# A change to a kernel

A Trainium2 kernel in raw Bass. Each change is traced through the code before it is run; then its result is given, and at the end why.

## The inputs

From the reference program:

~~~python
D_MODEL = 2048
BATCH = 1
SEQ = 512
DEPTH = 1
HEAD_DIM = 128
DN_HEADS = 6
DIL_HEADS = 4
NSA_HEADS = 6
DN_WIDTH = DN_HEADS * HEAD_DIM
DIL_WIDTH = DIL_HEADS * HEAD_DIM
NSA_WIDTH = NSA_HEADS * HEAD_DIM
MIX_WIDTH = DN_WIDTH + DIL_WIDTH + NSA_WIDTH
DN_CONV = 4
DN_CHUNK = 64
DT_MIN = 1e-3
DT_MAX = 1e-1
DIL_PATTERNS = ((128, 1), (512, 4), (2048, 16))
NSA_KV_GROUPS = 2
NSA_Q_PER_KV = NSA_HEADS // NSA_KV_GROUPS
CMP_LEN = 32
CMP_STRIDE = 16
CMP_HIDDEN = 256
SLC_BLOCK = 64
SLC_TOPK = 16
SLC_LOCAL = 2
SLC_Q_BLOCK = 32
WIN = 512
NSA_KV_COLS = 3 * 2 * NSA_KV_GROUPS * HEAD_DIM
NSA_GATE_COLS = 3 * NSA_HEADS
IN_COLS = 3 * DN_WIDTH + DN_WIDTH + 2 * DN_HEADS + 3 * DIL_WIDTH + NSA_WIDTH + NSA_KV_COLS + NSA_GATE_COLS
REL_BUCKETS = 32
REL_MAX_DIST = 2048
N_BIAS_HEADS = DIL_HEADS + NSA_HEADS
D_FF = 5632
FFN_CONV = 3
Q_BLOCK = 128
EPS = 1e-6
NEG = -1e30
kernel_name = 'hybrid_deltanet_dilated_nsa_convffn'
_drawn_inputs = setup_inputs
def setup_inputs(seed: int = 0) -> dict:
    key = jax.random.key(seed)
    ks = jax.random.split(key, 17)
    f32 = jnp.float32
    L = DEPTH
    def nrm(k, shape, scale):
        return jax.random.normal(k, shape, f32) * scale
    dt = jnp.exp(jax.random.uniform(ks[5], (L, DN_HEADS), f32, minval=math.log(DT_MIN), maxval=math.log(DT_MAX)))
    return {
        'x': nrm(ks[0], (BATCH, SEQ, D_MODEL), 1.0),
        'norm1_g': 1.0 + nrm(ks[1], (L, D_MODEL), 0.02),
        'w_in': nrm(ks[2], (L, D_MODEL, IN_COLS), D_MODEL ** -0.5),
        'dn_conv': nrm(ks[3], (L, DN_CONV, 3 * DN_WIDTH), DN_CONV ** -0.5),
        'dn_a_log': jnp.log(jax.random.uniform(ks[4], (L, DN_HEADS), f32, minval=1.0, maxval=16.0)),
        'dn_dt_bias': dt + jnp.log(-jnp.expm1(-dt)),
        'dn_norm_g': 1.0 + nrm(ks[6], (L, HEAD_DIM), 0.02),
        'cmp_pos': nrm(ks[7], (L, 2, CMP_LEN, HEAD_DIM), 0.02),
        'cmp_w1': nrm(ks[8], (L, 2, CMP_LEN * HEAD_DIM, CMP_HIDDEN), (CMP_LEN * HEAD_DIM) ** -0.5),
        'cmp_w2': nrm(ks[9], (L, 2, CMP_HIDDEN, HEAD_DIM), CMP_HIDDEN ** -0.5),
        'w_out': nrm(ks[10], (L, MIX_WIDTH, D_MODEL), MIX_WIDTH ** -0.5),
        'norm2_g': 1.0 + nrm(ks[11], (L, D_MODEL), 0.02),
        'ffn_up': nrm(ks[12], (L, D_MODEL, 2 * D_FF), D_MODEL ** -0.5),
        'ffn_conv': nrm(ks[13], (L, FFN_CONV, 2 * D_FF), FFN_CONV ** -0.5),
        'ffn_down': nrm(ks[14], (L, D_FF, D_MODEL), D_FF ** -0.5),
        'rel_bias': nrm(ks[15], (N_BIAS_HEADS, REL_BUCKETS), 0.2),
        'final_g': 1.0 + nrm(ks[16], (D_MODEL,), 0.02),
    }
def setup_inputs(seed=0):
    import zlib
    import numpy as np
    out = dict(_drawn_inputs(seed))
    spreads = {}
    factors = {'norm1_g': 4.112,
     'dn_norm_g': 7.334,
     'cmp_pos': 64.0,
     'norm2_g': 12.345,
     'final_g': 8.441,
     'rel_bias': 4.345}
    for name, (base, spread) in spreads.items():
        noise = np.random.default_rng([zlib.crc32(name.encode()), seed]).standard_normal(out[name].shape)
        drawn = base * np.exp(spread * noise) if base else spread * noise
        out[name] = jnp.asarray(drawn.astype(out[name].dtype))
    for name, factor in factors.items():
        out[name] = (out[name] * factor).astype(out[name].dtype)
    return out
~~~

## The kernel

This version passes the check below. Parts that the changes do not touch are left out, as marked.

~~~python
import math
from contextlib import ExitStack, contextmanager
from itertools import islice
import numpy as np
import concourse.bass as bass
from concourse import mybir
F32 = mybir.dt.float32
F32R = mybir.dt.float32r
ALU = mybir.AluOpType
ACT = mybir.ActivationFunctionType
AX = mybir.AxisListType
P = 128
SEQ = 512
D_MODEL = 2048
HD = 128
TB = SEQ // P
KT = D_MODEL // P
# ... lines 18 to 22 left out
FT = D_FF // P
GT = 4
N_GROUP = FT // GT
CMP_LEN, CMP_STRIDE, CMP_HID = 32, 16, 256
N_CMP = (SEQ - CMP_LEN) // CMP_STRIDE + 1
# ... lines 28 to 32 left out
QW = 512
# ... lines 34 to 36 left out
YLEN = 1024
# ... lines 38 to 43 left out
N_CST = K_LV + len(LEVELS)
# ... lines 45 to 50 left out
    def at(self, k=0, div=1, scale=1):
        v = scale * ((self.n + k) // div)
        return v if self.reg is None else self.reg * (scale * self.per // div) + v
    def enter(self, reg, per):
        self.reg, self.per, self.first = reg, per, self.n
# ... lines 56 to 68 left out
def program(nc, t):
    with ExitStack() as ctx:
        def sem(name):
            return ctx.enter_context(nc.semaphore(name))
        def sb(c, name, shape, dt=F32):
            return c.enter_context(nc.sbuf_tensor(name, shape, dt))
        h_at = -(-nc.sbuf_base // 128) * 128
# ... lines 76 to 81 left out
        cst = sb(ctx, "cst", [P, N_CST, P])
        eps_t = sb(ctx, "eps_t", [P, 1])
        one_t = sb(ctx, "one_t", [P, 1])
        bank = [ctx.enter_context(nc.psum_tensor(f"bank{i}", [P, QW], F32)) for i in range(8)]
        PB, W = bank[:4], bank[4:]
        ident, ones = cst[:, K_ID, :], cst[:, K_ONE, :]
        ob = [sb(ctx, f"head_out{g}", [P, SEQ]) for g in range(NSA_G)]
        mix_d = nc.dram_tensor("mix_scratch", (KT, P, SEQ), F32).ap()
        row_d = nc.dram_tensor("bias_row", (DIL_H + NSA_H, YLEN), F32)
        rows_d = nc.dram_tensor("bias_rows", (DIL_H + NSA_H, P, YLEN), F32)
# ... lines 92 to 99 left out
        def load_unit(sp):
# ... lines 101 to 104 left out
            src = t["weights"][u, :, :] if sp_u.reg is None else t["weights"][bass.ds(u, 1), :, :]
            if sp_u.reg is not None:
                src = src.rearrange("u p n -> p (u n)")
# ... lines 108 to 139 left out
        dve_chain, act_chain = sem("dve_chain"), sem("act_chain")
# ... lines 141 to 146 left out
        def link(dve, ins):
            step(ins)
            settle(dve)
# ... lines 150 to 157 left out
        def project(pe, pb, kt, tiles=None):
# ... lines 159 to 169 left out
        def filler(pe, units, before=None, first=0, done=0):
# ... lines 171 to 184 left out
        def spread_bias(sp, heads):
            sp.wait_ge(stored, STORED2)
            for h in heads:
                src = bass.AP(tensor=row_d, offset=h * YLEN, ap=[[0, P], [1, YLEN]])
                sp.dma_start(rows_d.ap()[h, :, :], src).then_inc(rows_in, 16)
        def load_table(sp, tab, heads, width):
            sp.wait_ge(rows_in, 16 * (DIL_H + NSA_H))
            for i, h in enumerate(heads):
                src = bass.AP(tensor=rows_d, offset=h * P * YLEN + P - 1, ap=[[YLEN - 1, P], [1, width]])
# ... lines 194 to 297 left out
        with ExitStack() as c2, nc.Block() as block:
# ... lines 299 to 305 left out
            ssq, rms = sb(c2, "dn_ssq", [P, TB]), sb(c2, "dn_rms", [P, TB])
# ... lines 307 to 346 left out
            def cumulate_pe(pe):
                pe.wait_ge(g_ok, 1)
                flat = gr[:].rearrange("p h b -> p (h b)")
# ... lines 350 to 367 left out
            def small_act(act):
# ... lines 369 to 372 left out
                astep(nc.scalar.activation(eb[:], sk[:, :, 0:DN_H].rearrange("p b h -> p h b"), ACT.Exp,
                                           scale=-1.0))
                astep(nc.scalar.activation(gate[:], sk[:, :, 2 * DN_H:].rearrange("p b c -> p c b"), ACT.Exp,
                                           scale=-1.0))
# ... lines 377 to 450 left out
                    m = nc.tensor.transpose(W[0][:, b * P:(b + 1) * P], B["A"][:, b * P:(b + 1) * P], ident)
# ... lines 452 to 459 left out
                        m = nc.tensor.transpose(W[3][:, c], B["T"][:, c], ident)
# ... lines 461 to 466 left out
                        m = nc.tensor.matmul(W[0][:, c], LT[:, lv, c], B["T"][:, c], start=True, stop=True)
# ... lines 468 to 534 left out
            def conv_steps(dve, h):
                link(dve, nc.vector.tensor_copy(cw[:], of_head(cwa, h)))
                for i, n in enumerate(("qp", "kp", "vp")):
# ... lines 538 to 545 left out
                    for k in (1, 2, 3):
                        settle(dve)
                        ins = nc.vector.scalar_tensor_tensor(
# ... lines 549 to 593 left out
            def scale_q(dve, h, part):
                if part < 2:
                    half = slice(part * SEQ // 2, (part + 1) * SEQ // 2)
# ... lines 597 to 631 left out
                link(dve, nc.vector.tensor_tensor(B["A"][:], W[2][:], B["D"][:], ALU.mult))
                nc.vector.tensor_tensor(v3(B["A"][:]), v3(B["A"][:]), bc(hp[:, C_BETA, :], P), ALU.mult)\
                    .then_inc(a_v, 1)
                dve.wait_ge(a_v, h + 1)
                link(dve, nc.vector.tensor_tensor(v3(B["T"][:]), v3(B["A"][:]), c3b(K_M1), ALU.mult))
                nc.vector.tensor_tensor(v3(B["T"][:]), c3b(K_ID), v3(B["T"][:]), ALU.subtract).then_inc(t_v, 1)
# ... lines 638 to 654 left out
                        nc.vector.tensor_tensor(B["T"][:], B["T"][:], W[2][:], ALU.subtract).then_inc(t_v, 1)
# ... lines 656 to 774 left out
        def attend_pe(pe, n, k, q, v, lg, PT, out, start, stop, fill, fills, after=None):
# ... lines 776 to 938 left out
        with ExitStack() as c4, nc.Block() as block:
# ... lines 940 to 949 left out
            pos = sb(c4, "cmp_pos", [P, 2, CMP_LEN])
# ... lines 951 to 987 left out
            def nsa_pe(pe, r, last):
# ... lines 989 to 996 left out
                def group(i):
                    return i // 2, i % 2
# ... lines 999 to 1089 left out
            def take_q(dve, r):
                for g in range(NSA_G):
# ... lines 1092 to 1094 left out
                    src = gate[:, c0:c0 + 3, :] if isinstance(c0, int) else gate[:, bass.ds(c0, 3), :]
                    step(nc.vector.tensor_copy(gs[:, 3 * g:3 * g + 3, :], src))
                settle(dve)
            def nsa_dve(dve, r, last):
# ... lines 1099 to 1110 left out
                for g in range(NSA_G):
                    dve.wait_ge(c_s, 2 * r + g + 1)
                    for b in range(TB):
                        a = TW_DIL - P - P * b + CMP_LEN - 1
                        ins = nc.vector.tensor_tensor(lc[:, g, b, :], W[g][:, b * N_CMP:(b + 1) * N_CMP],
# ... lines 1116 to 1241 left out
            def _(act):
# ... lines 1243 to 1254 left out
                for i in range(2):
                    split_hi(act, W1Q)
                    act.wait_ge(q_used, Q_CMP + W1Q * (i + 1))
                    nc.scalar.activation(hm[i][:], PB[2 + i][0:NC2, 0:CMP_HID], ACT.Gelu_apprx_tanh).then_inc(cm_a, 1)
# ... lines 1259 to 1263 left out
            def _(dve):
# ... lines 1265 to 1269 left out
                def blocks(i):
                    for g in range(NSA_G):
                        for a in range(2):
                            src = lg[:, 2 * i + g, CMP_STRIDE * a:CMP_STRIDE * (a + N_CMP)]\
                                .rearrange("p (c l) -> p c l", l=CMP_STRIDE)
                            dst = cb[:, CMP_STRIDE * a:CMP_STRIDE * (a + 1), g * N_CMP:(g + 1) * N_CMP]\
                                .rearrange("p l c -> p c l")
                            pp = pos[:, i, None, CMP_STRIDE * a:CMP_STRIDE * (a + 1)].to_broadcast([P, N_CMP, CMP_STRIDE])
                            ins = nc.vector.tensor_tensor(dst, src, pp, ALU.add)
# ... lines 1279 to 1282 left out
                def blocks_lo(i):
                    dve.wait_ge(cb_a, i + 1)
                    nc.vector.tensor_tensor(cb_lo[i], cb, cb_hi[i].bitcast(F32), ALU.subtract).then_inc(cb_l, 1)
                    dve.wait_ge(cb_l, i + 1)
                for u in range(UNITS):
                    if u in K_UNITS:
                        dve.wait_ge(q_used, Q4 - 12 + 4 * (u + 1))
                        nc.vector.tensor_tensor(KV_DST[u], PB[u % 4][:], r_row[:], ALU.mult).then_inc(kx_ev, 1)
# ... lines 1291 to 1321 left out
        CG = D_MODEL // QW
        HALF = SEQ // 2
        FAR, FARQ = 4, 4 * FFN_UNIT
        STEPQ, N_STEP = 18, CG * (N_GROUP - 1)
        c5 = ctx.enter_context(ExitStack())
        x1 = sb(c5, "x1_t", [P, KT, SEQ])
        f_hi, f_lo = sb(c5, "w_hi_far", [P, FAR, QW], F32R), sb(c5, "w_lo_far", [P, FAR, QW], F32R)
        blk = sb(c5, "w_raw_far", [P, 5, 2 * QW])
        raw_far.append(blk[:, 0:4, :].rearrange("p (s x) n -> p s (x n)", s=2))
        BX11, BX12, BX21, BX22, BD = (blk[:, i, :] for i in range(5))
        g_at = nc.sbuf_base
        g = sb(c5, "ffn_g", [P, 7, 2, SEQ], F32R)
# ... lines 1334 to 1352 stand in the diff
        Q5 = Q_HEAD + 8 * (NSA_R - 1)
        def far_hi(act, src):
            if act_q.n >= FARQ + FAR:
                act.wait_ge(q_used, act_q.at(1 - FAR))
            nc.scalar.activation(f_hi[:, act_q.n % FAR, :], src, ACT.Copy).then_inc(hi_done, 1)
            act_q.n += 1
        def far_lo(dve, src):
            dve.wait_ge(hi_done, dve_q.at(1))
            s = dve_q.n % FAR
            nc.vector.tensor_tensor(f_lo[:, s, :], src, f_hi[:, s, :].bitcast(F32), ALU.subtract).then_inc(lo_done, 1)
            dve_q.n += 1
        def unit_hi(act, n=1):
            for _ in range(n):
                act.wait_ge(raw_in[(act_q.n // 4) % 2], act_q.at(8, div=8, scale=16))
                far_hi(act, raw_quarter(act_q))
        def unit_lo(dve, n=1):
# ... lines 1369 to 1378 stand in the diff
            nc.scalar.activation(sq[:], x1[:, d, :], ACT.Square).then_inc(sq_a, 1)
        def add_square(dve, d):
            dve.wait_ge(sq_a, d + 1)
            dve.wait_ge(ss_v, d + 1)
            nc.vector.tensor_tensor(ssq[:], ssq[:], sq[:], ALU.add).then_inc(ss_v, 1)
        def residual(dve, d):
            dve.wait_ge(q_used, Q5 + (4 * (d + 1) if d > 1 else 10 + d))
            nc.vector.tensor_tensor(x1[:, d, :], x1[:, d, :], PB[d % 4][:], ALU.add).then_inc(wo_free, 1)
            dve.wait_ge(wo_free, 4 + d + 1)
        with nc.Block() as block:
            @block.sync
            def _(sp):
                for c in range(CG):
# ... lines 1392 to 1398 stand in the diff
            def _(pe):
                for u, kt in WO_FRONT[len(WO_EARLY):]:
# ... lines 1401 to 1407 left out
            def _(act):
# ... lines 1409 to 1418 left out
                act.wait_ge(g2_in, 48)
# ... lines 1420 to 1423 left out
            def _(dve):
# ... lines 1425 to 1428 left out
                nc.vector.memset(ssq[:], 0.0).then_inc(ss_v, 1)
# ... lines 1430 to 1439 left out
                dve.wait_ge(g2_in, 48)
                for d in range(H2A):
                    h2_low(dve, d)
        Q7 = Q5 + 16 * CG
        assert Q7 == FARQ
        QS = Q7 + 8 * GT
        QF = QS + STEPQ * N_STEP
        class Step:
            def __init__(self, k):
                self.k = k
            def at(self, mult, off):
                return mult * self.k + off
            def group(self):
                return self.k // CG + 1
        def g_tile(group, j):
            return g[:, 6 if j == 3 else 3 * (group % 2) + j, :, :]
# ... lines 1456 to 1461 left out
        LAST = (piece(BX11, 0), piece(BX11, 1), piece(BX12, 0), piece(BX12, 1),
                piece(BX21, 0), piece(BX21, 1), piece(BX22, 0), piece(BX22, 1),
                piece(BD, 0), piece(BD, 1), piece(BX11, 0), piece(BX11, 1),
# ... lines 1465 to 1477 stand in the diff
            SQ_SUMMED, SQ_SLOTS = KT - 4, 8
            OUT_PIECES = (*((d, d + 2) for d in range(0, KT - 2, 2)), (KT - 2, KT - 1), (KT - 1, KT))
            def fin_square(d):
                k = d % SQ_SLOTS
                return w_raw[:, k // 4, k % 4 * SEQ:(k % 4 + 1) * SEQ]
            rms_ps, rms_root, rms_ok, fin_v, out_s = (sem(f"rms_{n}") for n in "sum_ps root2 ok2 scaled out".split())
            def first_up_pe(pe):
                for u in range(2 * GT):
                    if u < 4:
                        pe.wait_ge(wo_free, 4 + KT - 4 + u + 1)
                    else:
                        pe.wait_ge(sc_v, u - 3)
                    for kt in range(KT):
                        s = pe_q.n % FAR
                        if u == 0:
                            pe.wait_ge(h2_v, kt + 1)
                        if kt % 4 == 0:
# ... lines 1495 to 1518 stand in the diff
                s = pe_q.n % FAR
                pe.wait_ge(lo_done, pe_q.at(1))
                if st.k % CG == 0:
                    pe.wait_ge(gl_v, st.at(1, kt + 1))
                x = g_tile(group, kt)
                for b in range(4):
                    if kt == 0:
                        pe.wait_ge(dn_free, st.at(4, b + 1))
                    for n, (w, part) in enumerate(((f_hi, 0), (f_lo, 0), (f_hi, 1))):
                        m = nc.tensor.matmul(W[b][:], w[:, s, b * P:(b + 1) * P], x[:, part, :],
                                             start=(kt == 0 and n == 0), stop=(kt == GT - 1 and n == 2))
                    if ends and kt == GT - 1 and b < 3:
                        m.then_inc(dn_ps, 1)
# ... lines 1532 to 1560 stand in the diff
                one = 16 * (2 if late else 1)
                two = 32 if late else 0
# ... lines 1563 to 1568 left out
                elif n == 5:
                    act.wait_ge(s_v, st.at(4, 2))
                elif n == 9:
                    act.wait_ge(in_db, st.at(32, IN0 + two + 16))
                elif n == 10:
                    act.wait_ge(s_v, st.at(4, 3))
                elif n == 12:
                    act.wait_ge(in_da, st.at(32, IN0 + two + 32))
                elif n == 13:
                    act.wait_ge(s_v, st.at(4, 4))
# ... lines 1579 to 1585 left out
            def last_hi(act, n):
                if n in LAST_READY:
                    signal, times = LAST_READY[n]
# ... lines 1589 to 1598 stand in the diff
                    return st.at(STEPQ, QS + n)
# ... lines 1600 to 1637 stand in the diff
                nc.vector.tensor_tensor(us[v], us[v], r2[:], ALU.mult).then_inc(sc_v, 1)
            def conv_up(dve, v, done, group, j):
# ... lines 1640 to 1649 stand in the diff
                dve.wait_ge(conv_v7, n + n)
                nc.vector.tensor_tensor(cg, cg, cv, ALU.mult).then_inc(prod_v, 1)
            def gate_lo(dve, n, group, j):
                dve.wait_ge(gh_a, n)
                dve.wait_ge(prod_v, n)
                x = g_tile(group, j)
                nc.vector.tensor_tensor(x[:, 1, :], cg, x[:, 0, :].bitcast(F32), ALU.subtract).then_inc(gl_v, 1)
            def down_add(dve, st, b):
                d = 4 * (st.k % CG) + b
                dve.wait_ge(q_used, st.at(STEPQ, QS + 16))
                dve.wait_ge(dn_free, st.at(4, 4 + b))
                nc.vector.tensor_tensor(x1[:, d, :], x1[:, d, :], W[b][:], ALU.add).then_inc(dn_free, 1)
            def first_sum(dve, st):
                dve.wait_ge(in_x21, st.at(16, IN0 + 16))
                dve.wait_ge(in_x22, st.at(16, IN0 + 16))
                nc.vector.tensor_tensor(BX21, BX21, BX22, ALU.add).then_inc(s_v, 1)
            def second_sum(dve, st):
                dve.wait_ge(s_v, st.at(4, 1))
                dve.wait_ge(in_x11, st.at(16, IN0 + 16))
                dve.wait_ge(lo_done, st.at(STEPQ, QS + 2))
                nc.vector.tensor_tensor(BX11, BX21, BX11, ALU.subtract).then_inc(s_v, 1)
            def fourth_sum(dve, st):
                dve.wait_ge(s_v, st.at(4, 2))
                dve.wait_ge(lo_done, st.at(STEPQ, QS + 4))
                nc.vector.tensor_tensor(BX12, BX12, BX11, ALU.subtract).then_inc(s_v, 1)
# ... lines 1675 to 1680 stand in the diff
                up, j = st.k // CG + 1, st.k % CG
                pup, pj = (up, j - 1) if j else (up - 1, GT - 1)
                prev = Step(st.k - 1)
                def add(b):
                    if before:
                        down_add(dve, prev, b)
                add(1)
                step_lo(dve, 4)
# ... lines 1689 to 1694 stand in the diff
                step_lo(dve, 6)
                step_lo(dve, 7)
# ... lines 1697 to 1702 left out
                dve.wait_ge(silu7, st.at(1, 4))
                dve.wait_ge(conv_v7, st.at(2, 8))
                nc.vector.tensor_tensor(cg, cg, cv, ALU.mult).then_inc(prod_v, 1)
# ... lines 1706 to 1712 stand in the diff
                step_lo(dve, 13)
                if not before:
                    t_low(dve, T3, 1, t3f[:, 1])
                gate_lo(dve, st.at(1, 4), pup, pj)
                step_lo(dve, 14)
# ... lines 1718 to 1734 stand in the diff
                if nxt is not None:
                    first_sum(dve, nxt)
                    step_lo(dve, 21)
                    second_sum(dve, nxt)
                else:
                    down_add(dve, st, 1)
# ... lines 1741 to 1768 stand in the diff
            @block.sync
            def _(sp):
                load_units(sp, FFN_UNIT + 2 * GT)
                src = t["ffn"]
                def load(dst, row, a, n, signal):
                    s = src[row, :, a * QW:(a + n) * QW] if isinstance(row, int) else \
                        src[bass.ds(row, 1), :, a * QW:(a + n) * QW].rearrange("u p n -> p (u n)")
                    sp.dma_start(dst, s).then_inc(signal, 16)
# ... lines 1777 to 1779 left out
                load(BX11, 0, 0, 2, in_x11)
                load(BX12, 0, 2, 2, in_x12)
# ... lines 1782 to 1794 stand in the diff
                    load(BX12, s + 1, 2, 2, in_x12)
                    split(13)
# ... lines 1797 to 1804 left out
                load(BX11, N_STEP, 10, 2, in_x11)
                sp.wait_ge(lo_done, QF + 4)
                load(BX12, N_STEP + 1, 0, 2, in_x12)
                sp.wait_ge(lo_done, QF + 6)
                load(BX21, N_STEP + 1, 2, 2, in_x21)
                for a, e in OUT_PIECES:
                    sp.wait_ge(fin_v, e)
                    sp.dma_start(t["out"][:, a:e, :], x1[:, a:e, :]).then_inc(out_s, 16)
                sp.wait_ge(out_s, 16 * len(OUT_PIECES))
            @block.tensor
            def _(pe):
                first_up_pe(pe)
                pe.wait_ge(t_lo, 6)
                for k in range(N_STEP):
                    step_pe(pe, Step(k))
                for c in range(CG):
# ... lines 1821 to 1833 stand in the diff
                    .then_inc(h2_a, 1)
            def between_act(act, j, half, n):
                if (j, half) == (0, 1):
                    t1_first(act, 2 * n)
                    t1_first(act, 2 * n + 1)
# ... lines 1839 to 1848 stand in the diff
                if (j, half) == (0, 1):
                    t1_raw(dve, 2 * n)
                    t1_raw(dve, 2 * n + 1)
                elif (j, half) == (1, 0):
                    t2_raw(dve, 2 * n)
                    t2_raw(dve, 2 * n + 1)
                elif (j, half) == (1, 1):
                    t4_raw(dve, 2 * n)
# ... lines 1857 to 1866 stand in the diff
            @block.scalar
            def _(act):
# ... lines 1869 to 1872 left out
                for j in range(GT):
                    for n in range(4):
                        unit_hi(act, 1)
                        between_act(act, j, 0, n)
# ... lines 1877 to 1883 stand in the diff
                    tap(act, 0, 0, j)
                    for n in range(4):
                        if j < GT - 1:
# ... lines 1887 to 1890 left out
                    act.wait_ge(conv_v7, 2 * j + 1)
                    nc.scalar.activation(cg, cg, ACT.Silu).then_inc(silu7, 1)
                    if j < GT - 1:
                        act.wait_ge(sc_v, 2 * j + 2)
                        tap(act, 1, 0, j)
                        act.wait_ge(prod_v, j + 1)
                        nc.scalar.activation(g_tile(0, j)[:, 0, :], cg, ACT.Copy).then_inc(gh_a, 1)
                act.wait_ge(q_used, QS)
                act.wait_ge(cp_a, 5)
                copy_out(act, uv, PB[3][:])
                act.wait_ge(h2_v, KT + 32)
                for a in range(2):
                    t_high(act, T3, a, t3f[:, a])
                for k in range(N_STEP):
                    step_act(act, Step(k))
                st = Step(N_STEP)
                act.wait_ge(sc_v, st.at(2, 8))
                tap(act, 1, N_GROUP - 1, GT - 1)
                last_hi(act, 4)
                act.wait_ge(prod_v, st.at(1, 4))
                nc.scalar.activation(g_tile(N_GROUP - 1, GT - 1)[:, 0, :], cg, ACT.Copy).then_inc(gh_a, 1)
                for n in range(5, 8):
                    last_hi(act, n)
                for d in range(KT):
# ... lines 1915 to 1917 left out
                    act.wait_ge(dn_free, 4 + 4 * N_STEP + d + 1)
                    if d >= SQ_SLOTS:
                        act.wait_ge(ss_v, KT + 1 + d - SQ_SLOTS + 1)
                    nc.scalar.activation(fin_square(d), x1[:, d, :], ACT.Square).then_inc(sq_a, 1)
                act.wait_ge(rms_ps, 2)
                nc.scalar.activation(r2[:], PB[0][:], ACT.Sqrt, bias=eps_t[:], scale=1.0 / D_MODEL).then_inc(rms_root, 1)
            def square_sum(dve, d):
                dve.wait_ge(sq_a, KT + d + 1)
                if d:
                    dve.wait_ge(ss_v, KT + 1 + d)
                    nc.vector.tensor_tensor(ssq[:], ssq[:], fin_square(d), ALU.add).then_inc(ss_v, 1)
                else:
                    nc.vector.tensor_copy(ssq[:], fin_square(d)).then_inc(ss_v, 1)
# ... lines 1931 to 1941 stand in the diff
                        between_dve(dve, j, 0, n)
                    if j == 0:
# ... lines 1944 to 1947 left out
                    nc.vector.tensor_tensor(ug, PB[2 * (j % 2)][:], r2[:], ALU.mult).then_inc(sc_v, 1)
                    conv_up(dve, 0, 2 * j + 1, 0, j)
                    if j < GT - 1:
# ... lines 1951 to 1954 left out
                        nc.vector.tensor_tensor(uv, PB[2 * (j % 2) + 1][:], r2[:], ALU.mult).then_inc(sc_v, 1)
# ... lines 1956 to 1958 left out
                    else:
                        dve.sem_inc(cp_a, 5)
                        dve.sem_inc(c_v, 1)
# ... lines 1962 to 1966 left out
                dve.wait_ge(cp_a, 6)
                dve.sem_inc(c_v, 2)
                for k in range(N_STEP):
                    step_dve(dve, Step(k), Step(k + 1) if k < N_STEP - 1 else None, k > 0)
# ... lines 1971 to 1976 stand in the diff
                far_lo(dve, LAST[4])
                gate_lo(dve, st.at(1, 4), N_GROUP - 1, GT - 1)
                for n in range(5, 8):
                    far_lo(dve, LAST[n])
                for c in range(CG):
                    if 0 < c < CG - 1:
                        for n in range(4):
                            far_lo(dve, LAST[4 * c + 4 + n])
                    for b in range(4):
                        if b < 3:
                            dve.wait_ge(dn_ps, 3 * c + b + 1)
                        else:
                            dve.wait_ge(q_used, QF + 4 * (c + 1))
                        dve.wait_ge(dn_free, 4 + 4 * N_STEP + 4 * c + b)
                        dst = x1[:, 4 * c + b, :]
                        nc.vector.tensor_tensor(dst, dst, W[b][:], ALU.add).then_inc(dn_free, 1)
                        if 0 < 4 * c + b < SQ_SUMMED:
                            square_sum(dve, 4 * c + b - 1)
                    if c == CG - 2:
# ... lines 1996 to 1999 left out
                for d in range(KT):
                    nc.vector.scalar_tensor_tensor(x1[:, d, :], x1[:, d, :], fg[:, d:d + 1], r2[:], ALU.mult, ALU.mult)\
# ... lines 2002 to 2009 left out
def constant_tiles():
# ... lines 2011 to 2020 left out
    for n, b in enumerate(LEVELS):
        out[:, K_LV + n] = level(b).T
# ... lines 2023 to 2032 left out
def stream(w_in, cmp_w1, w_out, ffn_up, ffn_down):
# ... lines 2034 to 2043 left out
        for part in range(4):
            columns(w_in, part * dn_w + h * HD)
    for h in range(DIL_H):
        for part in range(3):
# ... lines 2048 to 2082 left out
    last = np.concatenate(units[len(ups):], axis=1)
# ... lines 2084 to 2111 left out
        "cst": constant_tiles(),
# ... lines 2113 to 2122 left out
~~~

## The check

Each version is built for the chip and then run in the instruction-level simulator with its race detector on. The run must end, and the outputs must be finite and agree with the reference within bounds. A version can fail by a data race, a semaphore race, a deadlock, NaN or inf, wrong values, a read of memory that it has not written, or a refusal by the build. The simulator fills memory that was never written with NaN and refuses most reads of bytes that still belong to an earlier tile.

## Change 1, to the kernel above

~~~diff
--- before.py
+++ after.py
@@ -1334,19 +1334,19 @@
         t3_at = g_at + 3 * 2 * SEQ * 4
         t3f = nc.alloc_sbuf_tensor_at("t3_raw", [P, 2, 4, HALF], F32, offset=t3_at)
         g2, fg = sb(c5, "n2_g", [P, KT]), sb(c5, "fin_g", [P, KT])
-        fw = sb(c5, "ffn_w", [P, N_GROUP, 6 * GT])
-        y = nc.alloc_sbuf_tensor_at("y_parts", [P, 7, 2, 4, SEQ], F32R, offset=h_at)
-        t1f, t2f, t4f = (nc.alloc_sbuf_tensor_at(f"t{n}_raw", [P, 2, 4, SEQ], F32, offset=h_at + 8 * 4 * HALF * pos)
+        fwg = sb(c5, "ffn_wg", [P, 2, 6 * GT])
+        p5, ones_f = sb(c5, "ffn_p5", [P, HALF]), sb(c5, "ffn_ones", [P, P])
+        y = nc.alloc_sbuf_tensor_at("y_parts", [P, 14, 4, 2, HALF], F32R, offset=h_at)
+        t1f, t2f, t4f = (nc.alloc_sbuf_tensor_at(f"t{n}_raw", [P, 2, 4, 2, HALF], F32, offset=h_at + 8 * 4 * HALF * pos)
                          for n, pos in ((1, 6), (2, 10), (4, 12)))
         Y11, Y12, Y21, Y22, T1, T2, T3, T4 = (8, 0), (9, 1), (2, 4), (3, 5), (6, 7), (10, 11), (9, 1), (12, 13)
         PAIR_AT = (8, 0, 2, 4)
         H2A = GT
         def h2(d, part):
             a = PAIR_AT[d // 4]
-            return y[:, a // 2, part, d % 4, :]
-        def y_part(pos, part, kt=None):
-            h = slice(pos % 2 * HALF, pos % 2 * HALF + HALF)
-            return y[:, pos // 2, part, :, h] if kt is None else y[:, pos // 2, part, kt, h]
+            return y[:, a:a + 2, d % 4, part, :]
+        def pair3(ap):
+            return ap.rearrange("p (a n) -> p a n", a=2)
         ssq, sq = ob
         xr_in, g2_in, wo_free, h2_a, h2_v, sq_a, ss_v = (
             sem(n) for n in ("xr_in", "n2_g_in", "wo_free", "h2_a", "h2_v", "x1_sq", "x1_ss"))
@@ -1369,10 +1369,10 @@
             for _ in range(n):
                 far_lo(dve, raw_quarter(dve_q))
         def h2_high(act, d):
-            nc.scalar.activation(h2(d, 0), x1[:, d, :], ACT.Copy, scale=g2[:, d:d + 1]).then_inc(h2_a, 1)
+            nc.scalar.activation(h2(d, 0), pair3(x1[:, d, :]), ACT.Copy, scale=g2[:, d:d + 1]).then_inc(h2_a, 1)
         def h2_low(dve, d):
             dve.wait_ge(h2_a, d + 1)
-            nc.vector.scalar_tensor_tensor(h2(d, 1), x1[:, d, :], g2[:, d:d + 1], h2(d, 0).bitcast(F32),
+            nc.vector.scalar_tensor_tensor(h2(d, 1), pair3(x1[:, d, :]), g2[:, d:d + 1], h2(d, 0).bitcast(F32),
                                            ALU.mult, ALU.subtract).then_inc(h2_v, 1)
         def square(act, d):
             act.wait_ge(ss_v, d + 1)
@@ -1392,7 +1392,7 @@
                     sp.dma_start(x1[:, 4 * c:4 * c + 4, :], t["x_t"][:, 4 * c:4 * c + 4, :]).then_inc(xr_in, 16)
                 sp.dma_start(g2[:], t["g2"]).then_inc(g2_in, 16)
                 sp.dma_start(fg[:], t["final_g"]).then_inc(g2_in, 16)
-                sp.dma_start(fw[:], t["ffn_conv"]).then_inc(g2_in, 16)
+                sp.dma_start(fwg[:], t["ffn_conv"][:, 0:2, :]).then_inc(g2_in, 16)
                 load_units(sp, FFN_UNIT)
                 load_unit(sp)
             @block.tensor
@@ -1465,13 +1465,13 @@
                 piece(BX12, 0), piece(BX12, 1), piece(BX21, 0), piece(BX21, 1))
         with ExitStack() as c7, nc.Block() as block:
             cg, cv = ob[0][:], ob[1][:]
-            flat = cst[:].rearrange("p c n -> p (c n)")
-            ug, uv, p5 = flat[:, 2 * P:6 * P], flat[:, 6 * P:10 * P], flat[:, 10 * P:12 * P]
+            flat = cst[:].rearrange("p (x c) n -> p x (c n)", c=2)
+            ug, uv, low = (cst[:, 4 * i:4 * i + 4, :].rearrange("p c n -> p (c n)") for i in range(3))
+            UG1_LOW, UV1_LOW, UV0_LOW = flat[:, 1:6:4, :], flat[:, 3:6:2, :], flat[:, 2:5:2, :]
             us = (ug, uv)
             r2 = r_row
-            fwg = sb(c7, "ffn_wg", [P, 2, 2, 3, GT])
-            (sc_v, conv_v7, tap_a, silu7, prod_v, gh_a, gl_v, dn_free, dn_ps, taps_v, s_v, cp_a, c_v, t_hi, t_lo) = (
-                sem(f"ffn_{n}") for n in ("scaled conv tap silu prod g_hi g_lo down_free down_ps taps "
+            (sc_v, conv_v7, tap_a, silu7, prod_v, gh_a, gl_v, dn_free, dn_ps, taps_in, s_v, cp_a, c_v, t_hi, t_lo) = (
+                sem(f"ffn_{n}") for n in ("scaled conv tap silu prod g_hi g_lo down_free down_ps taps_in "
                                           "sums copied corner t_hi t_lo").split())
             in_x11, in_x12, in_x21, in_x22, in_da, in_db = block_in
             IN0 = 16
@@ -1495,24 +1495,30 @@
                             pe.wait_ge(lo_done, pe_q.at(1))
                         k = slice(kt % 4 * P, (kt % 4 + 1) * P)
                         for n, (w, part) in enumerate(((f_hi, 0), (f_lo, 0), (f_hi, 1))):
-                            m = nc.tensor.matmul(PB[u % 4][:], w[:, s, k], h2(kt, part),
+                            m = nc.tensor.matmul(pair3(PB[u % 4][:]), w[:, s, k], h2(kt, part),
                                                  start=(kt == 0 and n == 0), stop=(kt == KT - 1 and n == 2))
                         if kt % 4 == 3:
                             m.then_inc(q_used, 1)
                             pe_q.n += 1
                     if u == 0:
                         pe.wait_ge(ss_v, KT + 1)
-                        nc.tensor.matmul(W[0][:], ones, ssq[:], start=True, stop=True).then_inc(rms_ps, 1)
-            def product_pe(pe, out, moving, fresh, done):
+                        nc.tensor.matmul(W[0][:], ones_f[:], ssq[:], start=True, stop=True).then_inc(rms_ps, 1)
+            def product_pe(pe, bank, moving, wide, fresh, done):
+                both, main = bank[:], bank[:, 0:HALF]
                 for half in range(2):
                     s = pe_q.n % FAR
                     pe.wait_ge(lo_done, pe_q.at(1))
                     for kt in range(4):
-                        k = slice(kt * P, (kt + 1) * P)
-                        for n, (w, part) in enumerate(((f_hi, 0), (f_lo, 0), (f_hi, 1))):
-                            m = nc.tensor.matmul(out, w[:, s, k], y_part(moving[half], part, kt),
-                                                 start=(fresh and half == 0 and kt == 0 and n == 0),
-                                                 stop=(done and half == 1 and kt == 3 and n == 2), skip_group_check=True)
+                        w_h, w_l = (w[:, s, kt * P:(kt + 1) * P] for w in (f_hi, f_lo))
+                        x = y[:, moving[half], kt]
+                        new, last = fresh and half == 0 and kt == 0, done and half == 1 and kt == 3
+                        if wide:
+                            nc.tensor.matmul(both, w_h, x.rearrange("p h n -> p (h n)"),
+                                             start=new, stop=last, skip_group_check=True)
+                        else:
+                            nc.tensor.matmul(main, w_h, x[:, 0, :], start=new, stop=False, skip_group_check=True)
+                            nc.tensor.matmul(main, w_h, x[:, 1, :], start=False, stop=False, skip_group_check=True)
+                        m = nc.tensor.matmul(main, w_l, x[:, 0, :], start=False, stop=last, skip_group_check=True)
                     m.then_inc(q_used, 1)
                     pe_q.n += 1
             def down_quarter_pe(pe, st, group, kt, ends=False):
@@ -1532,29 +1538,32 @@
                 m.then_inc(q_used, 1)
                 pe_q.n += 1
             def step_pe(pe, st):
-                A, Bk, C = PB[st.k % 2][:, 0:HALF], PB[2][:, 0:HALF], PB[3][:, 0:HALF]
+                A, Bk, C = PB[st.k % 2], PB[2], PB[3]
                 down = st.k // CG
                 pe.wait_ge(cp_a, st.at(5, 1))
-                product_pe(pe, A, Y11, True, False)
+                product_pe(pe, A, Y11, False, True, False)
                 pe.wait_ge(c_v, st.at(3, 1))
-                product_pe(pe, Bk, Y21, True, True)
+                product_pe(pe, Bk, Y21, True, True, True)
                 down_quarter_pe(pe, st, down, 0)
                 pe.wait_ge(cp_a, st.at(5, 7))
-                product_pe(pe, A, T2, False, False)
+                product_pe(pe, A, T2, True, False, False)
                 pe.wait_ge(c_v, st.at(3, 2))
-                product_pe(pe, C, T1, True, False)
+                product_pe(pe, C, T1, False, True, False)
                 down_quarter_pe(pe, st, down, 1)
                 pe.wait_ge(cp_a, st.at(5, 9))
-                product_pe(pe, C, Y22, False, True)
+                product_pe(pe, C, Y22, True, False, True)
                 down_quarter_pe(pe, st, down, 2)
                 pe.wait_ge(t_lo, 8)
                 pe.wait_ge(cp_a, st.at(5, 8))
-                product_pe(pe, A, T3, False, False)
+                product_pe(pe, A, T3, True, False, False)
                 down_quarter_pe(pe, st, down, 3)
                 pe.wait_ge(cp_a, st.at(5, 10))
-                product_pe(pe, A, T4, False, True)
+                product_pe(pe, A, T4, True, False, True)
+            def tap_of(group, v, k, j):
+                n = (v * 3 + k) * GT + j
+                return fwg[:, group % 2, n:n + 1]
             def tap(act, v, group, j):
-                nc.scalar.activation((cg, cv)[v], us[v], ACT.Copy, scale=fwg[:, group % 2, v, 2, j:j + 1]).then_inc(tap_a, 1)
+                nc.scalar.activation((cg, cv)[v], us[v], ACT.Copy, scale=tap_of(group, v, 2, j)).then_inc(tap_a, 1)
             def step_hi(act, st, j):
                 n = j % STEPQ
                 late = STEPQ if j >= STEPQ else 0
@@ -1589,10 +1598,12 @@
                     per_step = 2 if signal in (in_da, in_db) else 1
                     act.wait_ge(signal, IN0 + 16 * (per_step * N_STEP + times))
                 far_hi(act, LAST[n])
+            def halves(bank):
+                return bank[:].rearrange("p (h n) -> p h n", h=2)
             def copy_out(act, dst, src):
                 nc.scalar.activation(dst, src, ACT.Copy).then_inc(cp_a, 1)
             def step_act(act, st):
-                A, C = PB[st.k % 2][:, 0:HALF], PB[3][:, 0:HALF]
+                A, C = PB[st.k % 2], PB[3]
                 up, j = st.k // CG + 1, st.k % CG
                 pup, pj = (up, j - 1) if j else (up - 1, GT - 1)
                 def q(n):
@@ -1600,38 +1611,39 @@
                 step_hi(act, st, 4)
                 step_hi(act, st, 5)
                 act.wait_ge(q_used, q(2))
-                copy_out(act, ug[:, 0:HALF], A)
+                copy_out(act, ug[:, 0:HALF], A[:, 0:HALF])
                 step_hi(act, st, 6)
                 act.wait_ge(sc_v, st.at(2, 8))
                 tap(act, 1, pup, pj)
                 for n in (7, 8, 9, 10):
                     step_hi(act, st, n)
                 act.wait_ge(q_used, q(7))
-                copy_out(act, ug[:, HALF:], A)
+                copy_out(act, UG1_LOW, halves(A))
                 step_hi(act, st, 11)
                 step_hi(act, st, 12)
                 act.wait_ge(q_used, q(9))
                 act.wait_ge(c_v, st.at(3, 3))
-                copy_out(act, p5, C)
+                copy_out(act, p5[:], C[:, 0:HALF])
                 act.wait_ge(prod_v, st.at(1, 4))
                 nc.scalar.activation(g_tile(pup, pj)[:, 0, :], cg, ACT.Copy).then_inc(gh_a, 1)
                 for n in (13, 14, 15, 16):
                     step_hi(act, st, n)
-                if j == 0:
-                    act.wait_ge(taps_v, st.group() + 1)
+                if j == 0 and up > 1:
+                    act.wait_ge(taps_in, 16 * (up - 1))
                 act.wait_ge(sc_v, st.at(2, 9))
                 act.wait_ge(gl_v, st.at(1, 4))
                 tap(act, 0, up, j)
                 step_hi(act, st, 17)
                 step_hi(act, st, 18)
                 act.wait_ge(q_used, q(15))
-                copy_out(act, uv[:, HALF:], A)
+                act.wait_ge(c_v, st.at(3, 5))
+                copy_out(act, UV1_LOW, halves(A))
                 act.wait_ge(conv_v7, st.at(2, 9))
                 nc.scalar.activation(cg, cg, ACT.Silu).then_inc(silu7, 1)
                 for n in (19, 20, 21):
                     step_hi(act, st, n)
                 act.wait_ge(q_used, q(18))
-                copy_out(act, uv[:, 0:HALF], A)
+                copy_out(act, UV0_LOW, halves(A))
             def step_lo(dve, j):
                 far_lo(dve, SOURCES[j % STEPQ])
             def scale_up(dve, v):
@@ -1640,10 +1652,9 @@
                 dst, u = (cg, cv)[v], us[v]
                 dve.wait_ge(sc_v, done)
                 dve.wait_ge(tap_a, done)
-                taps = fwg[:, group % 2, v]
-                link(dve, nc.vector.scalar_tensor_tensor(dst[:, 1:SEQ], u[:, 0:SEQ - 1], taps[:, 1, j:j + 1],
+                link(dve, nc.vector.scalar_tensor_tensor(dst[:, 1:SEQ], u[:, 0:SEQ - 1], tap_of(group, v, 1, j),
                                                          dst[:, 1:SEQ], ALU.mult, ALU.add))
-                nc.vector.scalar_tensor_tensor(dst[:, 2:SEQ], u[:, 0:SEQ - 2], taps[:, 0, j:j + 1],
+                nc.vector.scalar_tensor_tensor(dst[:, 2:SEQ], u[:, 0:SEQ - 2], tap_of(group, v, 0, j),
                                                dst[:, 2:SEQ], ALU.mult, ALU.add).then_inc(conv_v7, 1)
             def product_gate(dve, n):
                 dve.wait_ge(silu7, n)
@@ -1675,6 +1686,8 @@
             def third_sum(dve, st):
                 dve.wait_ge(lo_done, st.at(STEPQ, QS + 9))
                 nc.vector.tensor_tensor(BX21, BX22, BX11, ALU.subtract).then_inc(s_v, 1)
+            def added(dve, dst, src):
+                link(dve, nc.vector.tensor_tensor(dst, dst, src, ALU.add))
             def corner(dve, dst, src):
                 nc.vector.tensor_tensor(dst, dst, src, ALU.add).then_inc(c_v, 1)
             def step_dve(dve, st, nxt, before=True):
@@ -1689,6 +1702,8 @@
                 add(2)
                 dve.wait_ge(cp_a, st.at(5, 6))
                 dve.wait_ge(c_v, st.at(3, 3))
+                if before:
+                    added(dve, uv, low)
                 scale_up(dve, 1)
                 step_lo(dve, 5)
                 add(3)
@@ -1706,7 +1721,8 @@
                 step_lo(dve, 11)
                 dve.wait_ge(q_used, st.at(STEPQ, QS + 4))
                 dve.wait_ge(cp_a, st.at(5, 7))
-                corner(dve, ug[:, 0:HALF], PB[2][:, 0:HALF])
+                added(dve, ug[:, 0:HALF], PB[2][:, 0:HALF])
+                corner(dve, ug[:, 0:HALF], PB[2][:, HALF:])
                 step_lo(dve, 12)
                 if not before:
                     t_low(dve, T3, 0, t3f[:, 0])
@@ -1718,17 +1734,19 @@
                 step_lo(dve, 15)
                 dve.wait_ge(q_used, st.at(STEPQ, QS + 12))
                 dve.wait_ge(cp_a, st.at(5, 8))
-                corner(dve, ug[:, HALF:], PB[3][:, 0:HALF])
+                added(dve, ug[:, HALF:], low[:, HALF:])
+                added(dve, ug[:, HALF:], PB[3][:, 0:HALF])
+                corner(dve, ug[:, HALF:], PB[3][:, HALF:])
                 dve.wait_ge(c_v, st.at(3, 5))
                 scale_up(dve, 0)
                 step_lo(dve, 16)
-                if j == 0:
-                    tap_copy(dve, st.group(), up)
+                if j == 0 and up > 1:
+                    dve.wait_ge(taps_in, 16 * (up - 1))
                 conv_up(dve, 0, st.at(2, 9), up, j)
                 step_lo(dve, 17)
                 step_lo(dve, 18)
                 dve.wait_ge(cp_a, st.at(5, 10))
-                corner(dve, uv[:, HALF:], p5)
+                corner(dve, uv[:, HALF:], p5[:])
                 step_lo(dve, 19)
                 down_add(dve, st, 0)
                 step_lo(dve, 20)
@@ -1741,28 +1759,24 @@
                     down_add(dve, st, 2)
                     step_lo(dve, 21)
                     down_add(dve, st, 3)
-            def tap_copy(dve, group, parity):
-                dst = fwg[:, parity % 2].rearrange("p v k j -> p (v k j)")
-                nc.vector.tensor_copy(dst, fw[:, group, :]).then_inc(taps_v, 1)
-                dve.wait_ge(taps_v, group + 1)
             T_ORDER = {T1: 0, T2: 1, T4: 2, T3: 3}
             def t_high(act, T, a, src):
-                nc.scalar.activation(y_part(T[a], 0), src, ACT.Copy).then_inc(t_hi, 1)
+                nc.scalar.activation(y[:, T[a], :, 0, :], src, ACT.Copy).then_inc(t_hi, 1)
             def t_low(dve, T, a, src):
                 dve.wait_ge(t_hi, 2 * T_ORDER[T] + a + 1)
-                nc.vector.tensor_tensor(y_part(T[a], 1), src, y_part(T[a], 0).bitcast(F32), ALU.subtract).then_inc(t_lo, 1)
+                nc.vector.tensor_tensor(y[:, T[a], :, 1, :], src, y[:, T[a], :, 0, :].bitcast(F32), ALU.subtract).then_inc(t_lo, 1)
             def t_raw(dve, d, col, dst, minus):
                 nc.vector.scalar_tensor_tensor(dst, x1[:, d, col:col + HALF], g2[:, d:d + 1], minus, ALU.mult, ALU.subtract)\
                     .then_inc(h2_v, 1)
             def t1_raw(dve, k):
                 dve.wait_ge(h2_a, KT + k + 1)
-                t_raw(dve, k, HALF, t1f[:, 1, k % 4, k // 4 * HALF:(k // 4 + 1) * HALF], t2f[:, 0, k % 4, k // 4 * HALF:(k // 4 + 1) * HALF])
+                t_raw(dve, k, HALF, t1f[:, k // 4, k % 4, 1, :], t2f[:, k // 4, k % 4, 0, :])
             def t2_raw(dve, k):
                 dve.wait_ge(h2_v, KT + k + 1)
-                t_raw(dve, 8 + k, HALF, t2f[:, 1, k % 4, k // 4 * HALF:(k // 4 + 1) * HALF], t1f[:, 1, k % 4, k // 4 * HALF:(k // 4 + 1) * HALF])
+                t_raw(dve, 8 + k, HALF, t2f[:, k // 4, k % 4, 1, :], t1f[:, k // 4, k % 4, 1, :])
             def t4_raw(dve, k):
                 dve.wait_ge(h2_v, KT + 8 + k + 1)
-                t_raw(dve, 8 + k, 0, t4f[:, 1, k % 4, k // 4 * HALF:(k // 4 + 1) * HALF], t2f[:, 1, k % 4, k // 4 * HALF:(k // 4 + 1) * HALF])
+                t_raw(dve, 8 + k, 0, t4f[:, k // 4, k % 4, 1, :], t2f[:, k // 4, k % 4, 1, :])
             def t3_raw(dve, k):
                 dve.wait_ge(h2_a, KT + 8 + k + 1)
                 t_raw(dve, 8 + k, HALF, t3f[:, k // 4, k % 4, :], t3f[:, k // 4, k % 4, :])
@@ -1782,13 +1796,17 @@
                 sp.wait_ge(lo_done, QS)
                 load(BX21, 0, 4, 2, in_x21)
                 load(BX22, 0, 6, 2, in_x22)
-                with sp.Fori(0, N_STEP) as s:
+                for s in range(N_STEP):
                     def split(n):
                         sp.wait_ge(lo_done, s * STEPQ + (QS + n))
                     split(5)
                     load(piece(BD, 0), s, 10, 1, in_da)
                     sp.wait_ge(s_v, s * 4 + 4)
                     load(BX11, s + 1, 0, 2, in_x11)
+                    if s % CG == 1 and s // CG + 2 < N_GROUP:
+                        group = s // CG + 2
+                        sp.wait_ge(conv_v7, 8 * (group - 1))
+                        sp.dma_start(fwg[:, group % 2, :], t["ffn_conv"][:, group, :]).then_inc(taps_in, 16)
                     split(10)
                     load(piece(BD, 1), s, 11, 1, in_db)
                     split(12)
@@ -1821,13 +1839,13 @@
                     for kt in range(GT):
                         down_quarter_pe(pe, Step(N_STEP + c), N_GROUP - 1, kt, True)
                 pe.wait_ge(ss_v, KT + 1 + SQ_SUMMED)
-                nc.tensor.matmul(PB[0][:], ones, ssq[:], start=True, stop=False)
+                nc.tensor.matmul(PB[0][:], ones_f[:], ssq[:], start=True, stop=False)
                 for d in range(SQ_SUMMED, KT):
                     pe.wait_ge(sq_a, KT + d + 1)
-                    m = nc.tensor.matmul(PB[0][:], ones, fin_square(d), start=False, stop=(d == KT - 1))
+                    m = nc.tensor.matmul(PB[0][:], ones_f[:], fin_square(d), start=False, stop=(d == KT - 1))
                 m.then_inc(rms_ps, 1)
             def t1_first(act, k):
-                nc.scalar.activation(t2f[:, 0, k % 4, k // 4 * HALF:(k // 4 + 1) * HALF], x1[:, k, 0:HALF], ACT.Copy, scale=g2[:, k:k + 1])\
+                nc.scalar.activation(t2f[:, k // 4, k % 4, 0, :], x1[:, k, 0:HALF], ACT.Copy, scale=g2[:, k:k + 1])\
                     .then_inc(h2_a, 1)
             def t3_first(act, k):
                 nc.scalar.activation(t3f[:, k // 4, k % 4, :], x1[:, k, HALF:], ACT.Copy, scale=g2[:, k:k + 1])\
@@ -1839,10 +1857,10 @@
                 elif (j, half) == (2, 0):
                     T = (T1, T2)[n // 2]
                     act.wait_ge(h2_v, KT + 24)
-                    t_high(act, T, n % 2, (t1f, t2f)[n // 2][:, 1, :, n % 2 * HALF:(n % 2 + 1) * HALF])
+                    t_high(act, T, n % 2, (t1f, t2f)[n // 2][:, n % 2, :, 1, :])
                 elif (j, half) == (2, 1):
                     if n < 2:
-                        t_high(act, T4, n, t4f[:, 1, :, n * HALF:(n + 1) * HALF])
+                        t_high(act, T4, n, t4f[:, n, :, 1, :])
                     t3_first(act, 2 * n)
                     t3_first(act, 2 * n + 1)
             def between_dve(dve, j, half, n):
@@ -1857,10 +1875,10 @@
                     t4_raw(dve, 2 * n + 1)
                 elif (j, half) == (2, 0):
                     T = (T1, T2)[n // 2]
-                    t_low(dve, T, n % 2, (t1f, t2f)[n // 2][:, 1, :, n % 2 * HALF:(n % 2 + 1) * HALF])
+                    t_low(dve, T, n % 2, (t1f, t2f)[n // 2][:, n % 2, :, 1, :])
                 elif (j, half) == (2, 1):
                     if n < 2:
-                        t_low(dve, T4, n, t4f[:, 1, :, n * HALF:(n + 1) * HALF])
+                        t_low(dve, T4, n, t4f[:, n, :, 1, :])
                 elif (j, half) == (3, 0):
                     t3_raw(dve, 2 * n)
                     t3_raw(dve, 2 * n + 1)
@@ -1877,7 +1895,6 @@
                     if j == 0:
                         act.wait_ge(rms_ps, 1)
                         nc.scalar.activation(r2[:], W[0][:], ACT.Sqrt, bias=eps_t[:], scale=1.0 / D_MODEL).then_inc(rms_root, 1)
-                        act.wait_ge(taps_v, 1)
                     else:
                         act.wait_ge(gl_v, j)
                     act.wait_ge(sc_v, 2 * j + 1)
@@ -1931,11 +1948,11 @@
             @block.vector
             def _(dve):
                 dve.sem_inc(dn_free, 4)
+                link(dve, nc.vector.memset(ones_f[:], 1.0))
                 residual(dve, KT - 1)
                 for d in range(H2A, KT):
                     h2_low(dve, d)
                 add_square(dve, KT - 1)
-                tap_copy(dve, 0, 0)
                 for j in range(GT):
                     for n in range(4):
                         unit_lo(dve, 1)
@@ -1971,6 +1988,7 @@
                 st = Step(N_STEP)
                 dve.wait_ge(cp_a, st.at(5, 6))
                 dve.wait_ge(c_v, st.at(3, 3))
+                added(dve, uv, low)
                 scale_up(dve, 1)
                 conv_up(dve, 1, st.at(2, 8), N_GROUP - 1, GT - 1)
                 product_gate(dve, st.at(1, 4))
~~~

### Trace

1. Hunks in order.
- `fw` becomes `fwg` [P,2,24] in c5. `p5` and `ones_f` are new SBUF. `y` becomes [P,14,4,2,256], with t1f, t2f and t4f reshaped. `h2` returns [P,2,256], and `pair3` is added.
- `h2_high` and `h2_low` use 3-D patterns.
- The `fwg` DMA loads groups 0 and 1.
- ug, uv and `low` move to cst tiles 0..11. `taps_v` becomes `taps_in`.
- `first_up_pe` writes `pair3` outputs, and its matmul of `ssq` has `ones_f` as the stationary operand. `product_pe` gains `wide`.
- `step_pe` passes whole banks. `tap_of` is added.
- `step_act` copies two halves at once into UG1_LOW, UV1_LOW and UV0_LOW.
- `conv_up` uses `tap_of`. `added` is new, and `step_dve` gains adds of `low` and the upper bank halves.
- `tap_copy` is removed, and the T helpers are re-indexed.
- The SP `Fori` becomes a Python range with tap DMAs.
- Final sums use `ones_f`. DVE gains a memset and a last `added`.

2. Layout of `y`. The old size is 7·2·4·512·4 = 114688 bytes and the new is 14·4·2·256·4 = 114688. Position p now starts at 8192·p, and the t tensors sit at `h_at + 8 * 4 * HALF * pos` = 8192·pos. So t1f covers positions 6,7, t2f 10,11 and t4f 12,13, which are exactly T1, T2 and T4. `h2(0)` takes positions 8,9: 8 is in Y11 and 9 in Y12. d=15 gives a=4, kt 3, positions 4,5: Y21 and Y22. Every consumer index agrees.

3. Do the in-place T writes destroy unread raw data? `t1_raw` writes slot 1 of t1f and reads slot 0 of t2f. `t_high` writes slot 0 and `t_low` rewrites slot 1 elementwise over its own source. `act.wait_ge(h2_v, KT + 24)` follows all eight each of `t1_raw`, `t2_raw` and `t4_raw`, so slot 0 of t2f and raw slot 1 have been consumed by then. `t_low` waits `t_hi`. No raw value is lost.

4. PSUM accumulation. In step 0, A = PB[0]. Y11 is narrow with `start=new` on columns 0..255. The Trainium skill's PSUM page says a first matmul clears bits over the whole 2 KiB bank, so columns 256..511 have clear bits. T2 is wide and not fresh: the first `both` matmul adds in main and overwrites in the upper half, and later ones add in both. T3 and T4 add. C runs likewise: T1 narrow and fresh, Y22 wide. Bk starts wide. Each wide trip leaves w_h·hi + w_l·hi in main and w_h·lo above; narrow trips put all three terms in main. Width is 512 fp32, one bank. Stale upper-half data never enters a sum.

5. Sums. Does each output get its low part once? With c=2, `flat` block x is 256 columns: ug is x 0,1; uv x 2,3; low x 4,5.
- UG1_LOW = x 1,5: ug high half and low high half. `ug[:, HALF:]` gets A main after T2, low(T2), then both halves of PB[3]: Y11+T2+T1+Y22.
- ug low half: A after Y11, which is complete, plus both halves of PB[2].
- UV1_LOW = x 3,5: main and low after T2+T3, plus p5, which is narrow T1 and complete.
- UV0_LOW = x 2,4: all four.
- `added(dve, uv, low)` then adds both halves. In step 0 it is skipped, because uv came whole from PB[3]; after the loop it runs for step 39.
The four equal the old sums. The rearrange needs N_CST even; it is `K_LV + len(LEVELS)`, and the lines that give these two are left out, though old code used cst through tile 11.

6. Copy counts. cp_a is 6 before step 0; step k's copies are 5k+7 to 5k+11. q_used offsets are 2, 4, 5, 7, 9, 10, 12, 13, 15, 16, 18. ACT waits 2, 7, 9, 15, 18. PE T2 waits 5k+7, T3 5k+8, Y22 5k+9, T4 5k+10; Y11 waits 5k+1, the last copy of step k−2. For k=0 that is 1, supplied by `dve.sem_inc(cp_a, 5)` after DVE's linked work. No copy collides with a PE write.

7. Could the corners' extra bank reads be overtaken? c_v is 3 before step 0; corners give 3k+4, 3k+5, 3k+6. Bk waits 3k+1 (last step's first corner), C 3k+2. Each `added` goes through `link`, which settles, so its PSUM read is complete before the corner that signals. Step 39 ends at cp_a 206 and c_v 123, matching `st.at(5, 6)` and `st.at(3, 3)` at 40.

8. `low` reuse. Step k's UG1_LOW overwrites low's high half, which the deferred add in step k reads. ACT first executes `act.wait_ge(sc_v, st.at(2, 8))`; scale_up(1) follows the settled `added`, so the read is done. sc_v is 7 after the prologue and 8 after step 0's scale_up. UV1_LOW overwrites low's high half after corner 2's reads: `act.wait_ge(c_v, st.at(3, 5))`. UV0_LOW follows the same sc_v. p5's rewrite waits c_v 3k+3, after corner 3 of the prior step.

9. Taps. Groups 0 and 1 arrive under `g2_in` 48; act and dve both still wait 48 in the previous block, so removing `taps_v` opens nothing. At s=1 SP loads group 2 to slot 0 after conv_v7 ≥ 8. Group 0's last conv is count 2·0+8 in step 0, and each conv waits its tap_a, so ACT's reads precede too. At s=33, group 10 waits 72, reached in step 32. Readers wait 16·(up−1): step 4 wants 16, step 36 wants 144, and nine loads give 144.

10. Can a later load's increments satisfy an earlier wait? Group 3 issues at s=5 after `split(5)`, lo_done QS+95. Step 4 ends at QS+94, so DVE has passed its step-4 wait for 16, and its conv also waited ACT's tap behind ACT's wait. The loads never overlap. SP's conv wait is met by step s−1, so no cycle.

11. `ones_f`. The memset is linked before `add_square(KT-1)`, which produces ss_v KT+1; PE waits that. Matmul is fp32 by fp32. The old ident and ones tiles in cst are overwritten by ug only in this block, whose printed matmuls no longer read them.

12. Unrolled loads. `load` takes an int row through `src[row, ...]`, shape [P, n·512] as dst. Row s+1 reaches 40, already loaded after the loop. Part of the body is left out.

13. Operands. Added DVE ops take at most one PSUM input; SBUF inputs start at partition 0. The strided h2 moving operand and the copy outputs stay within the row. SBUF grows by 480 bytes net (1248 to 1728); the total cannot be formed.

14. Weighing: no printed line gives a fault. The riskiest access is the deferred read of `low` against the next UG1_LOW, closed by `act.wait_ge(sc_v, st.at(2, 8))`. What remains is unseen: N_CST parity, free space, omitted uses of removed names. The forecast is a pass.

Verdict before the run: it passes the check (chance of passing: 85 in 100).

### Result

The version passed the check. It also gave the right result on a Trainium2 chip.

## Why change 1 passed

A near version failed with a data race:

~~~text
RaceCondition: Single-core race (core 0)
READ(ffn_ones) without proper synchronization with prior op WRITE(ffn_ones) which is DVE instruction #1162, but this READ is only synchronized with DVE instructions through #1161.
Prior Instruction I-21170 : DVE Memset out=[dt.float32@ffn_ones_set:[[128, 128], [1, 128]]] mode=Const constant=1065353216  update:S[dve_chain]++1
Current Instruction I-9224 :  PE Matmult wait:S[x1_ss]>=17 out=[dt.float32@bank4_set:[[512, 128], [1, 512]]] in=[dt.float32@head_out0_set:[[512, 128], [1, 512]], dt.float32@ffn_ones_set:[[128, 128], [1, 128]]] start_tensor_calc=True stop_tensor_calc=True tile_size=(128, 128) tile_position=(0, 0)  update:S[rms_sum_ps]++1
~~~

From that version to this one (the hunks that bear on the fault; 3 others are left out):

~~~diff
--- before.py
+++ after.py
@@ -1951,9 +1949,9 @@
             def _(dve):
                 dve.sem_inc(dn_free, 4)
+                link(dve, nc.vector.memset(ones_f[:], 1.0))
                 residual(dve, KT - 1)
                 for d in range(H2A, KT):
                     h2_low(dve, d)
                 add_square(dve, KT - 1)
-                link(dve, nc.vector.memset(ones_f[:], 1.0))
                 for j in range(GT):
                     for n in range(4):
~~~

The easiest break was the new `ones_f`. PE's first reader is `nc.tensor.matmul(W[0][:], ones_f[:], ssq[:], start=True, stop=True)`. The wait printed directly in front of it is `pe.wait_ge(ss_v, KT + 1)`, that is 17. That count comes from `add_square(dve, KT - 1)` on DVE.

In this version `link(dve, nc.vector.memset(ones_f[:], 1.0))` stands before `residual(dve, KT - 1)`. The memset is therefore stepped and settled before DVE issues the add that makes 17, and one wait covers both `ssq` and `ones_f`.

The near version had the same line after `add_square(dve, KT - 1)`. Its message names the pair: DVE instruction #1162, the memset, which updates `dve_chain`, against PE I-9224, which waits only `x1_ss` >= 17. The read is synchronized through #1161, likely that add. Linking there held DVE back but told PE nothing.

The deciding rule comes from the message and the code: a semaphore wait covers only what precedes the increment that meets it. The Trainium skill's overview agrees that engines synchronize only through semaphores.

The later `ones_f` matmuls follow on PE; the first of them waits for a higher `ss_v` count and the others for `sq_a`. The near version's chip behaviour was not run.

The trace in hindsight. The forecast was right. Step 11 decided it: it placed the linked memset ahead of the `add_square(KT-1)` that supplies `ss_v` 17. The weighing in step 14 instead named the deferred read of `low` as riskiest; that closure holds too, at `sc_v` 2k+8. Step 5 left the parity of `N_CST` open, step 12 the unseen part of the loop, and step 13 the space total; the passing build and run settle these. Step 6's "after DVE's linked work" and step 11's reliance on settling rest partly on left-out lines.

To carry over. When an operand moves to a newly filled buffer, check that the fill completes before the particular increment its first reader on another engine waits for; chaining the fill on its own engine after that increment does not order the reader.
